# A change to a kernel

A Trainium2 kernel in raw Bass. Each change is traced through the code before it is run; then its result is given, and at the end why.

## The inputs

From the reference program:

~~~python
D_MODEL = 1024
BATCH = 1
SEQ = 256
DEPTH = 1
DEC_BATCH = 8
DEC_SEQ = 1
PAST_LEN = 1024
PAGE_SIZE = 128
POOL_WINDOWS = (2, 4, 8, 16)
N_POOL_GROUPS = len(POOL_WINDOWS)
POOL_GROUP_DIM = D_MODEL // 8
D_POOL = N_POOL_GROUPS * POOL_GROUP_DIM
POOL_STATE_LEN = max(POOL_WINDOWS) - 1
HEAD_DIM = 64
N_HEADS = D_MODEL // 128
D_ATT = N_HEADS * HEAD_DIM
Q_BLOCK = 128
FORGET_BIAS_INIT = 3.0
N_BRANCHES = 2
D_IN = D_POOL + 3 * D_ATT + N_HEADS + N_BRANCHES * D_MODEL
N_EXPERT_GROUPS = 4
EXPERTS_PER_GROUP = 8
N_EXPERTS = N_EXPERT_GROUPS * EXPERTS_PER_GROUP
TOP_K_IN_GROUP = 2
D_EXPERT = D_MODEL // 2
RMS_EPS = 1e-6
kernel_name = 'hybrid_pool_fox_hmoe_step'
~~~

The reference program's inputs, by name, type and shape:

~~~text
x_prompt: float32 [1, 256, 1024]
x_sample: float32 [8, 1, 1024]
cache_k: float32 [1, 80, 128, 8, 64]
cache_v: float32 [1, 80, 128, 8, 64]
cache_logf: float32 [1, 80, 128, 8]
state_pool: float32 [1, 8, 15, 512]
page_table: int32 [8, 8]
norm_mix: float32 [1, 1024]
w_in: float32 [1, 1024, 4104]
b_forget: float32 [1, 8]
w_pool: float32 [1, 4, 128, 128]
pool_scale: float32 [1, 512]
w_up_pool: float32 [1, 512, 1024]
w_up_att: float32 [1, 512, 1024]
w_out: float32 [1, 1024, 1024]
norm_ffn: float32 [1, 1024]
w_router_group: float32 [1, 1024, 4]
b_router_group: float32 [1, 4]
w_router_expert: float32 [1, 4, 1024, 8]
b_router_expert: float32 [1, 4, 8]
w_gate: float32 [1, 32, 1024, 512]
w_up: float32 [1, 32, 1024, 512]
w_down: float32 [1, 32, 512, 1024]
norm_final: float32 [1024]
~~~

## The kernel

This version passes the check below. Parts that the changes do not touch are left out, as marked.

~~~python
import numpy as np
import concourse.bass as bass
from concourse import mybir
from contextlib import ExitStack
F32 = mybir.dt.float32
I32 = mybir.dt.int32
ALU = mybir.AluOpType
ACT = mybir.ActivationFunctionType
AX = mybir.AxisListType
P = 128
D = 1024
DK = D // P
SEQ = 256
PB = SEQ // P
NS = 8
TOK = SEQ + NS
TPAD = SEQ + 32
HEADS, HD = 8, 64
DC = HEADS * HD
CC = DC // P
# ... lines 21 to 26 left out
PAD = 16
F2 = 64 + 8
GROUPS, PER_GROUP = 4, 8
EXPERTS = GROUPS * PER_GROUP
FE = 512
FC = FE // P
EPS = 1e-6
QSCALE = HD ** -0.5
BIG = 1e30
C_U, C_Q, C_K, C_V = 0, 1, 2, 3
# ... lines 37 to 39 left out
GPS = DC // P
CAP = 32
RANKS = 288
# ... lines 43 to 51 left out
def constants():
# ... lines 53 to 64 left out
        "sum8": sum8,
# ... lines 66 to 78 stand in the diff
        "own": (p[:, None] % 32 == np.arange(HEADS)[None, :]) * 1.0,
        "token": np.arange(3)[None, :] * P + p[:, None] * 1.0,
# ... lines 81 to 87 left out
def moe_constants():
# ... lines 89 to 92 left out
    return {
        "rank": np.tile(np.arange(1, RANKS + 1) * 1.0, (P, 1)),
# ... lines 95 to 97 left out
def columns(parts):
    at, out = 0, {}
# ... lines 100 to 103 left out
def build(nc, t):
    early, late, poolc, _ = constants()
    (ce, ne), (cl, nl), (cp, np_), (cm, nm) = columns(early), columns(late), columns(poolc), columns(moe_constants())
    ctx = ExitStack()
    with ctx:
        def sb(name, shape, dt=F32):
            return ctx.enter_context(nc.sbuf_tensor(name, shape, dt))
        def sem(name):
            return ctx.enter_context(nc.semaphore(name))
        ring = sb("ring", [P, RING * SLOT + P])
        x9 = sb("x9", [P, SLOT])
# ... lines 115 to 134 left out
        sqmoe = x9[:, 3 * D:4 * D]
        hT = sb("hT", [P, DK, TPAD])
        cea = sb("cea", [P, ne])
        cla = sb("cla", [P, nl])
        E = {n: cea[:, a:b] for n, (a, b) in ce.items()}
        L = {n: cla[:, a:b] for n, (a, b) in cl.items()}
        ident = E["ident"]
        nmix = sb("nmix", [P, DK])
# ... lines 143 to 157 stand in the diff
        stat = sb("stat", [P, 32])
# ... lines 159 to 165 stand in the diff
        NFRONT = 7150
        front = sb("front", [P, NFRONT])
        at = [0]
# ... lines 169 to 201 left out
        sqout2 = slot[6][:, 0:D]
        h2 = carve(3 * D, 0).rearrange("p (b n) -> p b n", b=3)
# ... lines 204 to 209 stand in the diff
        hE = carve(P).rearrange("p (c g s) -> p c g s", c=2, g=2)
# ... lines 211 to 217 left out
        pw = carve(3 * 2).rearrange("p (b i) -> p b i", b=3)
# ... lines 219 to 224 left out
        def temp(n):
# ... lines 226 to 235 stand in the diff
        selS = temp(3 * 2 * CAP).rearrange("p (b c s) -> p b c s", b=3, c=2)
        lst = temp(1)
        selE = part[:, 0:3 * 2 * 2 * EXPERTS].rearrange("p (b c i e) -> p b c i e", b=3, c=2, i=2)
        normf = temp(D)
        blkI = sb("blkI", [1, 1 + 2 * MAXOVER], I32)
        psum = ctx.enter_context(nc.psum_tensor("bank", [P, 8 * 512], F32))
        bank = [psum[:, i * 512:(i + 1) * 512] for i in range(8)]
        BIG0, BIG1, PART, SUM, QB, CHAIN, SCORES, TR = range(8)
        PAIR, PAIRT = (SCORES, QB), (TR, SUM)
        XBANK = (BIG0, BIG1, SCORES, TR)
        GATHER, GATEUP, TDOWN, SACC, ACC = BIG0, PART, SUM, BIG1, QB
        acc = psum[:, ACC * 512:(ACC + 4) * 512].rearrange("p (q b n) -> p q b n", q=4, b=2)
        filled = [sem(f"bank{i}_filled") for i in range(8)]
        taken = [sem(f"bank{i}_taken") for i in range(8)]
# ... lines 250 to 278 left out
        last_step, where, before = [-1] * FRONT, {}, {}
# ... lines 280 to 300 left out
        def assign(b, *label):
            if b is None:
                b = (BIG0, BIG1)[big[0] % 2]
# ... lines 304 to 310 stand in the diff
            elif step == "nat":
                assign(CHAIN, "natS", a)
# ... lines 313 to 337 left out
            elif step == "out":
                for half in range(2):
                    assign((PART, QB)[half], "opart", half), assign(SUM, "osum", half)
                for i in range(4):
                    assign((BIG0, BIG1, SCORES, TR)[i], "out", i)
            elif step == "norm":
# ... lines 344 to 350 stand in the diff
            sem(n) for n in ("x_sample_in", "x_prompt_in", "early_consts_in", "late_consts_in", "norm_mix_in", "forget_weights_in",
                             "page_index_in", "pool_weights_in", "router_in", "norm_final_in", "page_forgets_in"))
        out_tok, out_pool, out_y = sem("prompt_rows_written"), sem("outputs_written_by_pool"), sem("y_written")
# ... lines 354 to 359 stand in the diff
            "forget_logits_ready", "forget_exp", "forget_exp_plus_one", "forget_ln", "log_forget_ready", "page_forgets_summed"))
        s_ridx = sem("run_index_ready")
        s_xTs, in_bf = sem("x_sample_transposed"), sem("forget_bias_in")
        s_sqd, s_xT, s_rB, s_rootB, s_hT, s_diag, s_pif, s_pi, s_zero = (sem(n) for n in (
# ... lines 364 to 373 left out
        s_rr, s_slots, s_lst, s_blk, s_wr = (sem(n) for n in (
# ... lines 375 to 395 left out
        ident8 = ident[0:NS, 0:NS]
        BLOCKS = ((2, NS), (0, P), (1, P))
        BLOCKS_AT = 6
        def count_full(*label):
            b, n = turn[label]
            return filled[b], n + 1
        def count_taken(*label):
            b, n = turn[label]
            return taken[b], n + 1
# ... lines 405 to 426 left out
        block = ctx.enter_context(nc.Block())
        @block.sync
        def _(sp):
# ... lines 430 to 432 left out
            for kind, a in LOADS:
# ... lines 434 to 441 left out
                if kind == "w" and a in (1, 2):
                    ks = slice(DK // 2 * (a - 1), DK // 2 * a)
# ... lines 444 to 451 left out
            for n, q in enumerate(FREED):
                if q < FRONT:
                    sp.wait_ge(*count_used([i for i in STREAM if where[i] == q][-1]))
                elif q == 6:
                    sp.wait_ge(*count_full("pv", CC - 1))
                    sp.wait_ge(out_tok, 16 * 3)
                elif q == 7:
                    sp.wait_ge(*count_full("merge", DK - 1))
                elif q == 8:
                    sp.wait_ge(s_merge, DK)
                else:
                    sp.wait_ge(s_inj, 1)
                load_matrix(sp, *ORDER[n], q)
            def slot_used(n):
                e, m = ORDER[n - NSLOT]
                sp.wait_ge(s_gu if m < 2 else s_dn, e + 1)
            for n in range(NSLOT, len(ORDER)):
# ... lines 469 to 473 left out
                elif m == 0:
                    slot_used(n + 1)
                    for half in range(2):
                        for gu_half in range(2):
                            src = t[("w_gate", "w_up")[gu_half]][0, LAST].rearrange("(p k) f -> p k f", p=P)
                            ks = slice(4 * half, 4 * half + 4)
# ... lines 480 to 503 left out
        def _(pool):
            g = nc.gpsimd
            links = [0]
            def link(ins):
                links[0] += 1
                ins.then_inc(l_pool, 1)
                pool.wait_ge(l_pool, links[0])
# ... lines 511 to 529 left out
            for i, (step, a) in enumerate(PLAN):
# ... lines 531 to 536 left out
                elif step == "nat" and a in (C_K, C_V):
# ... lines 538 to 540 left out
                    for b in range(PB):
                        pool.wait_ge(*count_taken("nat", a, b))
# ... lines 543 to 549 stand in the diff
                    link(g.tensor_tensor(winA[:, 2:, now], winB[:, 1:, now], winB[:, 1:, PAD - 4:PAD - 4 + SEQ], ALU.add))
                    link(g.tensor_tensor(winB[:, 2, now], winA[:, 3, now], winA[:, 3, PAD - 8:PAD - 8 + SEQ], ALU.add))
                elif step == "psum":
                    pool.wait_ge(*count_full("forgetT"))
# ... lines 554 to 561 left out
                    g.dma_start(t["new_pool_prompt"][0, 0], unew[0:PLEN]).then_inc(out_tok, 16)
# ... lines 563 to 571 stand in the diff
            act.dma_start(pidx[:], t["page_table"].rearrange("b j -> j b"), allow_slow_non_contiguous=True).then_inc(in_pidx, 16)
# ... lines 573 to 577 left out
            def full(*label):
                act.wait_ge(*count_full(*label))
                return bank[turn[label][0]]
            links = [0]
            def link(ins):
                links[0] += 1
                ins.then_inc(l_act, 1)
                act.wait_ge(l_act, links[0])
            squared = [0]
            def mean_square(b, n, out):
                if squared[0]:
                    act.wait_ge(s_sq, squared[0])
                squared[0] += 1
                s.activation(out[0:n, :], x[0:n, b, :], ACT.Square, scale=D ** -0.5, accum_out=rowsq[0:n, b]).then_inc(s_sq, 1)
            def square_root(blocks, count):
                act.wait_ge(s_sq, count)
                s.activation(root[:, blocks], rowsq[:, blocks], ACT.Sqrt, bias=eps).then_inc(s_rt, 1)
# ... lines 595 to 602 left out
            s.copy(rootB, bank[CHAIN][:, 0:TOK]).then_inc(s_rootB, 1)
            def late_loads():
                act.dma_start(cla[:], t["c_late"]).then_inc(in_cl, 16)
# ... lines 606 to 618 stand in the diff
                    a, n = a // CC, a % CC
                    scale = QSCALE if a == C_Q else 1.0
# ... lines 621 to 682 left out
                elif step == "out":
# ... lines 684 to 688 left out
                    for half in range(2):
                        src = full("opart", half)
                        act.wait_ge(filled[SUM], turn["osum", half][1])
                        s.copy(part[:], src[:]).then_inc(taken[turn["opart", half][0]], 1)
                elif step == "norm":
# ... lines 694 to 709 stand in the diff
                    s.activation(warm, eps, ACT.Exp)
# ... lines 711 to 734 left out
            s.activation(sqend[:, 0:QUART], bank[SACC][:, 0:QUART], ACT.Square, scale=D ** -0.5, accum_out=rowsq[:, 2]).then_inc(s_sq, 1)
            act.wait_ge(s_comb, n_later + EXPERTS)
            for half in range(2):
# ... lines 738 to 748 stand in the diff
            for q in range(2, 4):
                act.dma_start(y_s[q], yq[q * CAP:q * CAP + NS]).then_inc(out_ys, 16)
        @block.vector
        def _(dve):
            v = nc.vector
            links = [0]
            def link(ins):
                links[0] += 1
                ins.then_inc(l_dve, 1)
                dve.wait_ge(l_dve, links[0])
            def full(*label):
                dve.wait_ge(*count_full(*label))
                return bank[turn[label][0]]
# ... lines 762 to 768 left out
            def roots(blocks, squares, count):
                a, r, t2 = rowsq[:, blocks], root[:, blocks], rowt[:, blocks]
                dve.wait_ge(s_sq, squares)
                dve.wait_ge(s_rt, count)
                link(v.tensor_scalar(a, a, EPS, -0.5, ALU.add, ALU.mult))
                link(v.reciprocal(r, r))
                link(v.tensor_tensor(t2, r, r, ALU.mult))
                link(v.tensor_tensor(t2, t2, a, ALU.mult))
                return v.scalar_tensor_tensor(r, t2, 1.5, r, ALU.add, ALU.mult)
# ... lines 778 to 794 stand in the diff
            dve.wait_ge(in_ce, 16)
            v.tensor_scalar(ridx[:], bank[SUM][:, 0:NS], float(RUNS), E["row"], ALU.mult, ALU.add).then_inc(s_ridx, 1)
# ... lines 797 to 802 left out
            for b, n in BLOCKS:
                ins = v.tensor_scalar(diag[0:n, b, 0:n], ident[0:n, 0:n], root[0:n, b], None, ALU.mult)
# ... lines 805 to 818 left out
            def run_plan():
                for step, a in PLAN:
# ... lines 821 to 861 left out
                    elif step == "sprod":
                        dve.wait_ge(*count_taken("proj", C_K, CC - 1))
                        link(v.memset(prod, 0.0))
                        for f in range(2):
                            r = slice(HD * f, HD * f + HD)
                            ins = v.tensor_tensor(prod[r, f], sT[r, C_Q], sT[r, C_K], ALU.mult)
                        ins.then_inc(s_prod2, 1)
                    elif step == "snew":
                        v.tensor_copy(scs[:, :, PAGES].rearrange("p b (c f) -> p b c f", f=2),
                                      full("snew")[:, 0:NS * HEADS].rearrange("p (f c b) -> p b c f", f=2, c=CC)).then_inc(taken[CHAIN], 1)
                    elif step == "pool":
                        src = full("pool")
# ... lines 874 to 880 stand in the diff
                        dve.wait_ge(s_qb[b % 2], 16 * (b // 2) + 16)
                        v.tensor_tensor(ks, ks, qb[:, b % 2].unsqueeze(1).to_broadcast([P, 2, DC]), ALU.mult).then_inc(s_kprod, 1)
                        dve.wait_ge(s_kprod, a + 1)
                        v.tensor_reduce(scs[:, b, 2 * pair:2 * pair + 2], ks.rearrange("p j (h d) -> p j h d", h=HEADS), AX.X, ALU.add).then_inc(s_kused, 1)
# ... lines 885 to 895 left out
                    elif step == "dsums":
                        dve.wait_ge(s_pex, 1)
                        v.tensor_reduce(sums, scs[:, :, 0:PAGES].rearrange("p b j h -> p b h j"), AX.X, ALU.add).then_inc(s_psm, 1)
                        for f in range(2):
                            r = slice(HD * f, HD * f + HD)
                            ins = v.tensor_tensor(prod[r, 0], sT[r, C_V], pnew.rearrange("p b (c f) -> p f c b", f=2)[r, f], ALU.mult)
# ... lines 902 to 919 left out
                            v.scalar_tensor_tensor(pr[:, 0:P], src[:, 0:P], cq[:, 0, hh:hh + 1], L["mask"][:, P:2 * P], ALU.add, ALU.add)
                            v.scalar_tensor_tensor(pr[:, P:3 * P], src[:, P:3 * P], cq[:, 1, hh:hh + 1], L["mask"], ALU.add, ALU.add).then_inc(taken[PAIR[f]], 1)
# ... lines 922 to 933 left out
                        v.scalar_tensor_tensor(gates[:, a], gates[:, a], 1.0, full("up", a)[:, 0:TOK], ALU.add, ALU.mult).then_inc(taken[turn["up", a][0]], 1)
# ... lines 935 to 943 left out
                            v.scalar_tensor_tensor(xs, full("osum", half)[0:NS], 0.5, xs, ALU.mult, ALU.add).then_inc(taken[SUM], 1)
                            add_out(half)
                    elif step == "norm":
                        dve.wait_ge(s_merge, DK)
                        dve.wait_ge(out_pool, 16 * 6)
                        dve.wait_ge(out_tok, 16 * 3)
# ... lines 950 to 966 stand in the diff
                link(v.tensor_reduce(top, values, AX.X, ALU.max))
                link(v.tensor_tensor(scratch, values, top.to_broadcast([P, 3, n]), ALU.is_equal))
                link(v.tensor_tensor(scratch, scratch, L["first"][:, EXPERTS - n:].unsqueeze(1).to_broadcast([P, 3, n]), ALU.mult))
                link(v.tensor_reduce(r_top, scratch, AX.X, ALU.max))
                link(v.tensor_tensor(out, scratch, r_top.to_broadcast([P, 3, n]), ALU.is_equal))
# ... lines 972 to 977 left out
            def turned(n):
                dve.wait_ge(s_xt, n + 1)
                for c in range(2):
                    ins = v.tensor_tensor(xgT[:, c], bank[GATHER][:, c * P:(c + 1) * P].rearrange("p (g s) -> p g s", g=4),
                                          nq[:, c].unsqueeze(2).to_broadcast([P, 4, CAP]), ALU.mult)
# ... lines 983 to 1005 stand in the diff
# ... lines 1006 to 1014 left out
                for c, e in enumerate((e1, e2)):
                    link(v.tensor_tensor(ra, e, rankp, ALU.mult))
                    link(v.tensor_reduce(rank[:, :, c], ra, AX.X, ALU.add))
# ... lines 1018 to 1026 stand in the diff
                v.tensor_tensor(over.rearrange("p (e j) -> p e j", j=8), src[:, 2 * EXPERTS:3 * EXPERTS].unsqueeze(2).to_broadcast([P, EXPERTS, 8]),
                                L["block"].unsqueeze(1).to_broadcast([P, EXPERTS, 8]), ALU.is_gt).then_inc(taken[PART], 1)
            def list_blocks():
                dve.wait_ge(*count_taken("tables"))
# ... lines 1031 to 1078 left out
            def later_block(r):
# ... lines 1080 to 1091 left out
                gate_up(r + EXPERTS)
# ... lines 1093 to 1099 stand in the diff
            dve.wait_ge(s_comb, n_later + EXPERTS)
            ysq = yst.rearrange("p b (q n) -> p q b n", q=4)
# ... lines 1102 to 1116 stand in the diff
            v.scalar_tensor_tensor(yq, bank[SACC][:, 0:QUART], root[:, 2], normq, ALU.mult, ALU.mult).then_inc(s_fin, 1)
        @block.tensor
        def _(pe):
            m = nc.tensor
            def free(*label):
                b, n = turn[label]
# ... lines 1123 to 1140 stand in the diff
                pe.wait_ge(*count_taken("osum", 1))
                pe.wait_ge(*count_taken("datt", NS - 1))
                for i in range(len(TPOSE)):
                    pe.wait_ge(*count_taken("hT", i))
                for q in range(4):
                    m.matmul(bank[ACC + q], ident, x[:, 0:PB, q * QUART:(q + 1) * QUART], start=True, stop=False, skip_group_check=True)
                for g in range(4):
                    last = m.matmul(bank[SACC][CAP * g:CAP * (g + 1), 0:QUART], ident[0:NS, 0:CAP], x[0:NS, 2, g * QUART:(g + 1) * QUART],
                                    start=True, stop=False, skip_group_check=True)
                last.then_inc(s_inj, 1)
# ... lines 1151 to 1192 left out
            def keep_warm(b, n):
                m.matmul(bank[b][:, 0:n * P], ident, ident.unsqueeze(1).to_broadcast([P, n, P]), start=True, stop=True, skip_group_check=True)
# ... lines 1195 to 1206 stand in the diff
            m.matmul(bank[PART], wf[0:1, 0, HEADS:HEADS + 1].to_broadcast([1, P]), ones[0:1].unsqueeze(1).to_broadcast([1, 4, P]), start=True, stop=True)
# ... lines 1208 to 1227 left out
            for step, a in PLAN:
# ... lines 1229 to 1238 left out
                elif step == "nat":
# ... lines 1240 to 1252 left out
                    elif a == C_U:
                        out = free("last")
                        for n in range(CC):
# ... lines 1256 to 1265 stand in the diff
                    m.matmul(out[:, 0:NS * HEADS], ones, prod.rearrange("p f c b -> p (f c b)"), start=True, stop=True).then_inc(filled[CHAIN], 1)
# ... lines 1267 to 1375 left out
                elif step == "out":
                    w = [wait_loaded(pe, "out", i).rearrange("p (k n) -> p k n", k=CC) for i in range(2)]
                    for half in range(2):
# ... lines 1379 to 1383 left out
                        last.then_inc(filled[turn["opart", half][0]], 1)
                    for i in range(2 * PB):
# ... lines 1386 to 1432 stand in the diff
                    turn_tokens(0)
# ... lines 1434 to 1485 left out
            def later_block(r):
# ... lines 1487 to 1493 stand in the diff
                pe.wait_ge(s_xgT, r + (EXPERTS + 1))
# ... lines 1495 to 1499 left out
                pe.wait_ge(s_slot[later_home[2]], 16 * r + (later_base[2] + 16))
# ... lines 1501 to 1507 stand in the diff
        "w_pool", "pool_scale", "w_up_pool", "w_up_att", "w_out", "norm_ffn", "w_router_group", "b_router_group",
# ... lines 1509 to 1527 left out
~~~

## The check

Each version is built for the chip and then run in the instruction-level simulator with its race detector on. The run must end, and the outputs must be finite and agree with the reference within bounds. A version can fail by a data race, a semaphore race, a deadlock, NaN or inf, wrong values, a read of memory that it has not written, or a refusal by the build. The simulator fills memory that was never written with NaN and refuses most reads of bytes that still belong to an earlier tile.

## Change 1, to the kernel above

~~~diff
--- before.py
+++ after.py
@@ -66,13 +66,10 @@
     }
     mask = np.zeros((P, 2 * P))
     mask[:, P:] = np.where(t <= s, 0.0, -BIG)
-    valid = np.ones((P, 3))
-    valid[NS:, 2] = 0
     late = {
         "later": (s > t),
         "earlier": (s < t),
         "mask": mask,
-        "valid": valid,
         "first": np.tile(np.arange(EXPERTS, 0, -1.0), (P, 1)),
         "block": np.tile(np.arange(1, 9) * float(CAP), (P, 1)),
         "part": p[:, None] * 1.0,
@@ -143,15 +140,15 @@
         nffn = sb("nffn", [P, DK])
         ones = sb("ones", [P, P])[:]
         wf = sb("wf", [P, DK, 32])
-        wre = sb("wre", [P, GROUPS, DK * PER_GROUP])
-        wrg = sb("wrg", [P, DK * GROUPS])
+        blocks = sb("blocks", [P, 256])
         wr = sb("wr", [P, DK, EXPERTS + GROUPS])
-        br = sb("br", [EXPERTS + GROUPS, 1])
+        br = blocks[:, 0:EXPERTS + GROUPS]
         bf = sb("bf", [F2, 1])
-        pscale = sb("pscale", [P, CC])
+        scales = sb("scales", [P, CC + DK])
+        pscale, nffnK = scales[:, 0:CC], scales[:, CC:]
         pidx = sb("pidx", [PAGES, NS], I32)
         pidf = sb("pidf", [PAGES, NS])
-        psrow = sb("psrow", [CC, P])
+        psrow = sb("psrow", [CC + DK, P])
         ridx = sb("ridx", [P, NS], I32)
         part = sb("part", [P, DC])
         rootB = part[:, 0:TOK]
@@ -159,7 +156,7 @@
         hmax, hsum, hinv = (stat[:, i:i + 4].rearrange("p (f b) -> p f b", f=2) for i in (0, 4, 8))
         nmax = stat[0:NS * HEADS, 12:13]
         rs4 = stat[:, 16:20].rearrange("p (b h) -> p b h", b=PB)
-        eps, warm = stat[:, 20:21], stat[:, 21:22]
+        eps, warm, halfsq, halfroot = stat[:, 20:21], stat[:, 21:22], stat[:, 22:24], stat[:, 24:25]
         rowsq = sb("rowsq", [P, 3, 1])
         root = sb("root", [P, 3, 1])
         rowt = sb("rowt", [P, 3, 1])
@@ -204,6 +201,7 @@
         xg = carve(QUART)
         xgT = carve(QUART).rearrange("p (c g s) -> p c g s", c=2, g=4)
         sel = carve(2 * 3 * CAP).rearrange("p (i b n) -> p i b n", i=2, b=3)
+        xT1 = front[:, at[0]:at[0] + D].rearrange("p (k t) -> p k t", k=DK)
         back = carve(2 * SROW).rearrange("p (i n) -> p i n", i=2)
         gu = carve(QUART)
         sg = carve(P).rearrange("p (c g s) -> p c g s", c=2, g=2)
@@ -226,10 +224,10 @@
             used[0] += n
             assert used[0] <= DK * TPAD
             return hTf[:, used[0] - n:used[0]]
-        lgT = temp(3 * P)
         lg = temp(3 * 36).rearrange("p (b n) -> p b n", b=3)
-        ra, em, e1, e2, rr = (temp(3 * 32).rearrange("p (b n) -> p b n", b=3) for _ in range(5))
-        cs, over, ones8 = wre[:].rearrange("p g n -> p (g n)"), wf[:].rearrange("p k n -> p (k n)"), L["mask"]
+        ra, e1, e2, rr = (temp(3 * 32).rearrange("p (b n) -> p b n", b=3) for _ in range(4))
+        em8, first8, top8, ra8 = (temp(3 * 8).rearrange("p (b n) -> p b n", b=3) for _ in range(4))
+        cs, over, ones8 = blocks[:], wf[:].rearrange("p k n -> p (k n)"), L["mask"]
         r_gm, r_m1, r_m2, r_top, r_gs, r_ts, tex = (temp(3).unsqueeze(2) for _ in range(7))
         r_oh, r_t4, gex = (temp(3 * GROUPS).rearrange("p (b n) -> p b n", b=3) for _ in range(3))
         rank = temp(6).rearrange("p (b c) -> p b c", b=3)
@@ -304,7 +302,8 @@
                 big[0] += 1
             turn[label] = (b, fills[b])
             fills[b] += 1
-        TPOSE = [(QB, 2, 0), (BIG0, 0, 0), (BIG1, 0, 1), (SCORES, 1, 0), (TR, 1, 1)]
+        TPOSE = [(QB, 2, range(DK)), (BIG0, 0, range(4)), (BIG1, 0, range(4, 8)), (SCORES, 1, range(4)), (TR, 1, range(4, 6)), (BIG0, 1, range(6, 8))]
+        rows_of = (P, P, NS)
         for step, a in PLAN:
             if step == "proj":
                 assign(None, "proj", a // CC, a % CC)
@@ -344,7 +343,7 @@
                 for i, (b, _, _) in enumerate(TPOSE):
                     assign(b, "hT", i)
             elif step == "route":
-                assign(PART, "logits"), assign(SUM, "logitsT"), assign(BIG0, "ranks"), assign(PART, "tables")
+                assign(PART, "logits"), assign(SUM, "logits0"), assign(BIG0, "ranks"), assign(PART, "tables")
         s_slot = [sem(f"slot{i}_loaded") for i in range(NSLOT)]
         s_pages = [sem(f"slot{i}_pages_loaded") for i in range(FRONT)]
         in_xs, in_xp, in_ce, in_cl, in_nm, in_wf, in_pidx, in_pool, in_route, in_nf, in_lfp = (
@@ -354,6 +353,7 @@
         l_dve = sem("dve_link")
         s_rt, s_half, s_prod, s_smp = (sem(n) for n in ("square_roots_ready", "first_half_squared", "half_products_ready", "sample_rows_combined"))
         out_ys = sem("y_sample_written")
+        s_hsum, s_h2 = sem("half_squares_summed"), sem("second_rows_normalised")
         s_fin2, s_rsum = sem("second_block_ready"), sem("row_squares_summed")
         s_sq, l_act, s_h, s_pad = sem("mean_squares_ready"), sem("act_link"), sem("rows_normalised"), sem("pads_set")
         s_fz, s_fexp, s_fw, s_fln, s_lf, s_lfd = (sem(n) for n in (
@@ -543,7 +543,7 @@
                     g.dma_start(t[f"new_{k}_prompt"][0, 0].rearrange("(b p) h d -> p b (h d)", p=P), tok[:, a - C_K]).then_inc(out_tok, 16)
                 elif step == "psum" and a == 0:
                     pool.wait_ge(*count_taken("proj", C_U, CC - 1))
-                    pool.wait_ge(in_pool, 16 * 4)
+                    pool.wait_ge(in_pool, 16 * 5)
                     link(g.tensor_tensor(winA[:, :, now], uP[:, :, now], uP[:, :, PAD - 1:PAD - 1 + SEQ], ALU.add))
                     link(g.tensor_tensor(winB[:, :, now], winA[:, 1:, now], winA[:, 1:, PAD - 2:PAD - 2 + SEQ], ALU.add))
                 elif step == "psum" and a == 1:
@@ -563,9 +563,9 @@
                     pool.wait_ge(*count_taken("natS", C_U))
                     g.dma_start(t["new_pool_sample"][0, :, PLEN - 1, :], samp[96:96 + NS]).then_inc(out_pool, 16)
                     g.dma_start(t["new_pool_sample"][0, :, 0:PLEN - 1, :], t["state_pool"][0, :, 1:PLEN, :]).then_inc(out_pool, 16)
-                    pool.wait_ge(in_route, 16 * 5)
-                    g.tensor_copy(wr[:, :, 0:EXPERTS].rearrange("p k (g e) -> p k g e", g=GROUPS), wre[:].rearrange("p g (k e) -> p k g e", k=DK)).then_inc(s_wr, 1)
-                    g.tensor_copy(wr[:, :, EXPERTS:], wrg[:].rearrange("p (k g) -> p k g", k=DK)).then_inc(s_wr, 1)
+                    pool.wait_ge(in_route, 16 * (GROUPS + 4))
+                    pool.wait_ge(*count_taken("pool"))
+                    g.tensor_tensor(wr[:], wr[:], nffnK.unsqueeze(2).to_broadcast([P, DK, EXPERTS + GROUPS]), ALU.mult).then_inc(s_wr, 1)
         @block.scalar
         def _(act):
             s = nc.scalar
@@ -606,13 +606,15 @@
                 act.dma_start(cpa[:], t["c_pool"]).then_inc(in_pool, 16)
                 act.dma_start(state[0:NS * PLEN, :], t["state_pool"][0].rearrange("b j n -> (b j) n")).then_inc(in_pool, 16)
                 act.dma_start(wpool[:], t["w_pool"][0].rearrange("g p n -> p g n")).then_inc(in_pool, 16)
-                act.dma_start(psrow[:], t["pool_scale"][0].rearrange("(g p) -> g p", p=P)).then_inc(in_pool, 16)
+                act.dma_start(psrow[0:CC], t["pool_scale"][0].rearrange("(g p) -> g p", p=P)).then_inc(in_pool, 16)
+                act.dma_start(psrow[CC:], t["norm_ffn"][0].rearrange("(k p) -> k p", p=P)).then_inc(in_pool, 16)
             def router_loads():
                 act.dma_start(nffn[:], t["norm_ffn"][0].rearrange("(p k) -> p k", p=P)).then_inc(in_route, 16)
-                act.dma_start(wre[:], t["w_router_expert"][0].rearrange("g (p k) e -> p g (k e)", p=P)).then_inc(in_route, 16)
-                act.dma_start(wrg[:], t["w_router_group"][0].rearrange("(p k) g -> p (k g)", p=P)).then_inc(in_route, 16)
-                act.dma_start(br[0:EXPERTS], t["b_router_expert"][0].rearrange("g (e o) -> (g e) o", o=1)).then_inc(in_route, 16)
-                act.dma_start(br[EXPERTS:EXPERTS + GROUPS], t["b_router_group"].rearrange("o n -> n o")).then_inc(in_route, 16)
+                for g in range(GROUPS):
+                    act.dma_start(wr[:, :, g * PER_GROUP:(g + 1) * PER_GROUP], t["w_router_expert"][0, g].rearrange("(k p) e -> p k e", p=P)).then_inc(in_route, 16)
+                act.dma_start(wr[:, :, EXPERTS:], t["w_router_group"][0].rearrange("(k p) g -> p k g", p=P)).then_inc(in_route, 16)
+                act.dma_start(br[:, 0:EXPERTS], t["b_router_expert"][0].rearrange("g e -> (g e)").partition_broadcast(P)).then_inc(in_route, 16)
+                act.dma_start(br[:, EXPERTS:], t["b_router_group"].rearrange("o n -> (o n)").partition_broadcast(P)).then_inc(in_route, 16)
             late_loads()
             for step, a in PLAN:
                 if step == "proj":
@@ -694,16 +696,27 @@
                     act.wait_ge(out_tok, 16 * 3)
                     act.wait_ge(s_pad, 7)
                     s.activation(warm, eps, ACT.Sqrt)
-                    for i, (b, n) in enumerate(BLOCKS):
-                        if b == 2:
-                            act.wait_ge(*count_taken("osum", 1))
-                            act.wait_ge(*count_full("up", DK - 1))
+                    act.wait_ge(*count_taken("osum", 1))
+                    mean_square(2, NS, sqmoe)
+                    for i in range(2):
+                        act.wait_ge(*count_taken("out", i))
+                    mean_square(0, P, sqmoe)
+                    square_root(slice(0, 3, 2), 4)
+                    for half in range(2):
+                        s.copy(hT[:, 4 * half:4 * half + 4, 0:P], full("hT", 1 + half)[:].rearrange("p (k t) -> p k t", k=4)).then_inc(taken[TPOSE[1 + half][0]], 1)
+                    s.copy(hT[:, :, SEQ:TOK], full("hT", 0)[:, 0:DK * NS].rearrange("p (k t) -> p k t", k=DK)).then_inc(taken[TPOSE[0][0]], 1)
+                    for half in range(2):
+                        act.wait_ge(*count_taken("out", 2 + half))
+                        act.wait_ge(s_sq, 4 + half)
+                        s.activation(sqmoe[:, 0:512], x[:, 1, half * 512:(half + 1) * 512], ACT.Square, scale=D ** -0.5, accum_out=halfsq[:, half:half + 1]).then_inc(s_sq, 1)
+                        if half == 0:
+                            s.copy(xT1[:, 0:4], full("hT", 3)[:].rearrange("p (k t) -> p k t", k=4)).then_inc(taken[TPOSE[3][0]], 1)
                         else:
-                            act.wait_ge(*count_taken("out", 2 * b))
-                            act.wait_ge(*count_taken("out", 2 * b + 1))
-                        mean_square(b, n, sqmoe)
-                        if b != 2:
-                            square_root(slice(0, 3, 2) if b == 0 else slice(1, 2), 4 + b)
+                            s.copy(xT1[:, 6:8], full("hT", 5)[:, 0:256].rearrange("p (k t) -> p k t", k=2)).then_inc(taken[TPOSE[5][0]], 1)
+                    act.wait_ge(s_hsum, 1)
+                    s.activation(root[:, 1], rowsq[:, 1], ACT.Sqrt, bias=eps).then_inc(s_rt, 1)
+                    act.wait_ge(s_hsum, 2)
+                    s.activation(h2[:, 1].rearrange("t (k p) -> t p k", k=DK), x[:, 1].rearrange("t (p k) -> t p k", k=DK), ACT.Copy, scale=root[:, 1]).then_inc(s_h2, 1)
                 elif step == "route":
                     act.wait_ge(s_inj, 1)
                     act.dma_start(normf, t["norm_final"].partition_broadcast(P)).then_inc(in_nf, 16)
@@ -738,11 +751,11 @@
                 if half:
                     act.wait_ge(s_prod, 1)
                 for b in range(PB):
-                    act.wait_ge(s_sq, 6 + 2 * half + b)
+                    act.wait_ge(s_sq, 7 + 2 * half + b)
                     s.activation(sqend[:, 0:512].rearrange("p (q n) -> p q n", q=2), acc[:, 2 * half:2 * half + 2, b], ACT.Square, scale=D ** -0.5,
                                  accum_out=rs4[:, b, half:half + 1]).then_inc(s_sq, 1)
             act.wait_ge(s_rsum, 2)
-            square_root(slice(0, 3), 10)
+            square_root(slice(0, 3), 11)
             act.wait_ge(s_rsum, 3)
             s.activation(yst[:, 1], yst[:, 1], ACT.Copy, scale=root[:, 1]).then_inc(s_fin2, 1)
             act.wait_ge(s_fin, 2)
@@ -778,17 +791,6 @@
             def normalise(b, n):
                 v.tensor_scalar(h2[0:n, b].rearrange("t (k p) -> t p k", k=DK), x[0:n, b].rearrange("t (p k) -> t p k", k=DK), root[0:n, b], None,
                                 ALU.mult).then_inc(s_h, 1)
-            def transposed(banks):
-                for i in banks:
-                    k, b, half = TPOSE[i]
-                    src = full("hT", i)
-                    if b == 2:
-                        v.tensor_tensor(hT[:, :, SEQ:TOK], src[:, 0:DK * NS].rearrange("p (k t) -> p k t", k=DK),
-                                        nffn[:].unsqueeze(2).to_broadcast([P, DK, NS]), ALU.mult).then_inc(taken[k], 1)
-                    else:
-                        ks = slice(4 * half, 4 * half + 4)
-                        v.tensor_tensor(hT[:, ks, b * P:(b + 1) * P], src[:].rearrange("p (k t) -> p k t", k=4),
-                                        nffn[:, ks].unsqueeze(2).to_broadcast([P, 4, P]), ALU.mult).then_inc(taken[k], 1)
             dve.wait_ge(in_pidx, 16)
             v.tensor_copy(pidf[:], pidx[:]).then_inc(s_pif, 1)
             dve.wait_ge(s_pi, 1)
@@ -874,7 +876,7 @@
                         for n in range(CC):
                             ins = v.scalar_tensor_tensor(pooledT[:, n, SEQ:TOK], sT[:, C_U, n], 1.0 / WINDOWS[n] - 1.0, src[:, n * NS:(n + 1) * NS], ALU.mult, ALU.add)
                         ins.then_inc(s_spool, 1)
-                        v.tensor_copy(pscale[:], src[:, CC * NS:CC * NS + CC]).then_inc(taken[QB], 1)
+                        v.tensor_copy(scales[:], src[:, CC * NS:CC * NS + CC + DK]).then_inc(taken[QB], 1)
                     elif step == "keys":
                         b, pair = a // 4, a % 4
                         ks = wait_loaded(dve, "K", b).rearrange("p (j n) -> p j n", j=PAGES)[:, 2 * pair:2 * pair + 2]
@@ -950,17 +952,28 @@
                         link(roots(slice(0, 3, 2), 4, 2))
                         normalise(2, NS)
                         normalise(0, P)
-                        dve.wait_ge(in_route, 16 * 5)
+                        dve.wait_ge(in_route, 16 * (GROUPS + 4))
                         add_out(2)
                         add_out(3)
-                        for half in range(2):
-                            dve.wait_ge(*count_full("opart", half))
-                        for i in range(2 * PB):
-                            dve.wait_ge(*count_full("out", i))
-                        transposed(range(3))
-                        link(roots(slice(1, 2), 5, 3))
-                        normalise(1, P)
-                        transposed(range(3, 5))
+                        src = full("hT", 4)
+                        v.tensor_copy(xT1[:, 4:6], src[:, 0:256].rearrange("p (k t) -> p k t", k=2)).then_inc(taken[TPOSE[4][0]], 1)
+                        dve.wait_ge(s_sq, 6)
+                        v.tensor_tensor(rowsq[:, 1], halfsq[:, 0:1], halfsq[:, 1:2], ALU.add).then_inc(s_hsum, 1)
+                        dve.wait_ge(s_hsum, 1)
+                        link(v.tensor_scalar(halfroot, rowsq[:, 1], EPS, -0.5, ALU.add, ALU.mult))
+                        src = full("logits0")
+                        link(v.memset(lg[:, 2], 0.0))
+                        for b, at in ((0, 0), (2, 36)):
+                            n = rows_of[b]
+                            ins = v.scalar_tensor_tensor(lg[0:n, b], src[0:n, at:at + 36], root[0:n, b], br[0:n], ALU.mult, ALU.add)
+                        ins.then_inc(taken[SUM], 1)
+                        a, r, t2 = halfroot, root[:, 1], rowt[:, 1]
+                        dve.wait_ge(s_rt, 3)
+                        link(v.reciprocal(r, r))
+                        link(v.tensor_tensor(t2, r, r, ALU.mult))
+                        link(v.tensor_tensor(t2, t2, a, ALU.mult))
+                        v.scalar_tensor_tensor(r, t2, 1.5, r, ALU.add, ALU.mult).then_inc(s_hsum, 1)
+                        dve.wait_ge(s_hsum, 2)
                     elif step == "route":
                         route()
             def first_of_equals(out, values, top, n, scratch):
@@ -983,23 +996,26 @@
                 ins.then_inc(s_xgT, 1)
             def route():
                 src = full("logits")
-                link(v.memset(lgT[0:36, TOK:3 * P], 0.0))
-                v.tensor_scalar(lgT[0:36, 0:TOK], src[0:36, 0:TOK], br[:, 0:1], None, ALU.add).then_inc(taken[PART], 1)
+                v.scalar_tensor_tensor(lg[:, 1], src[:, 0:36], root[:, 1], br[:], ALU.mult, ALU.add).then_inc(taken[PART], 1)
                 link(v.memset(wE, 0.0))
-                v.tensor_copy(lg, full("logitsT")[:, 0:3 * 36].rearrange("p (b n) -> p b n", b=3)).then_inc(taken[SUM], 1)
-                dve.wait_ge(*count_taken("logitsT"))
+                dve.wait_ge(*count_taken("logits"))
                 grp = lg[:, :, EXPERTS:]
                 first_of_equals(r_oh, grp, r_gm, GROUPS, r_t4)
                 v.tensor_tensor(gex, grp, r_gm.to_broadcast([P, 3, GROUPS]), ALU.subtract).then_inc(s_gsh, 1)
-                link(v.tensor_scalar(r_oh, r_oh, BIG, -BIG, ALU.mult, ALU.add))
-                link(v.tensor_tensor(em.rearrange("p b (g e) -> p b g e", g=GROUPS), lg[:, :, 0:EXPERTS].rearrange("p b (g e) -> p b g e", g=GROUPS),
-                                     r_oh.unsqueeze(3).to_broadcast([P, 3, GROUPS, PER_GROUP]), ALU.add))
-                first_of_equals(e1, em, r_m1, EXPERTS, ra)
-                link(v.scalar_tensor_tensor(em, e1, -2 * BIG, em, ALU.mult, ALU.add))
-                first_of_equals(e2, em, r_m2, EXPERTS, ra)
-                link(v.tensor_tensor(rr, e1, e2, ALU.add))
-                v.tensor_tensor(rr, rr, L["valid"].unsqueeze(2).to_broadcast([P, 3, EXPERTS]), ALU.mult).then_inc(s_rr, 1)
+                by_group = r_oh.unsqueeze(3).to_broadcast([P, 3, GROUPS, PER_GROUP])
+                link(v.tensor_tensor(ra.rearrange("p b (g e) -> p b g e", g=GROUPS), lg[:, :, 0:EXPERTS].rearrange("p b (g e) -> p b g e", g=GROUPS), by_group, ALU.mult))
+                link(v.tensor_reduce(em8, ra.rearrange("p b (g e) -> p b e g", g=GROUPS), AX.X, ALU.add))
+                first_of_equals(first8, em8, r_m1, PER_GROUP, ra8)
+                link(v.scalar_tensor_tensor(em8, first8, -2 * BIG, em8, ALU.mult, ALU.add))
+                first_of_equals(top8, em8, r_m2, PER_GROUP, ra8)
+                link(v.tensor_tensor(ra8, first8, top8, ALU.add))
+                def spread(out, chosen):
+                    return v.tensor_tensor(out.rearrange("p b (g e) -> p b g e", g=GROUPS), by_group,
+                                           chosen.unsqueeze(2).to_broadcast([P, 3, GROUPS, PER_GROUP]), ALU.mult)
+                spread(rr, ra8).then_inc(s_rr, 1)
                 v.tensor_tensor(tex, r_m2, r_m1, ALU.subtract).then_inc(s_tsh, 1)
+                spread(e1, first8)
+                link(spread(e2, top8))
                 dve.wait_ge(in_moe, 16)
                 v.scalar_tensor_tensor(rankp, full("ranks")[:, 0:96].rearrange("p (b n) -> p b n", b=3), 1.0, rr, ALU.add, ALU.mult).then_inc(taken[BIG0], 1)
                 dve.wait_ge(*count_taken("ranks"))
@@ -1018,9 +1034,10 @@
                     v.tensor_tensor(selE[:, :, c, 0], e, L["token"].unsqueeze(2).to_broadcast([P, 3, EXPERTS]), ALU.mult)
                     link(v.tensor_tensor(selE[:, :, c, 1], e, wts[:, c].unsqueeze(2).to_broadcast([P, 3, EXPERTS]), ALU.mult))
                     link(v.tensor_tensor(wE, wE, selE[:, :, c, 1], ALU.add))
+                    if c == 0:
+                        turned(0)
                 v.tensor_tensor(selS, M["rank"][:, 0:CAP].unsqueeze(1).unsqueeze(1).to_broadcast([P, 3, 2, CAP]),
                                 rank.unsqueeze(3).to_broadcast([P, 3, 2, CAP]), ALU.is_equal).then_inc(s_slots, 1)
-                turned(0)
             def slot_table():
                 src = full("tables")
                 link(v.tensor_copy(tabs, src[:, 0:2 * EXPERTS]))
@@ -1093,7 +1110,7 @@
                 hidden(r + EXPERTS)
                 rows(r + EXPERTS, 0)
             n_later = later_blocks(dve, later_block)
-            dve.wait_ge(s_sq, 5)
+            dve.wait_ge(s_sq, 6)
             v.memset(rowsq[:], 1.0).then_inc(s_pad, 1)
             dve.wait_ge(in_nf, 16)
             dve.wait_ge(in_nq, 16 * 4)
@@ -1102,15 +1119,15 @@
             nfq = normf.rearrange("p (q n) -> p q n", q=4)
             for half in (1, 0):
                 if half == 0:
-                    dve.wait_ge(s_sq, 8)
+                    dve.wait_ge(s_sq, 9)
                 qs = slice(2 * half, 2 * half + 2)
                 v.tensor_tensor(ysq[:, qs], acc[:, qs], nfq[:, qs].unsqueeze(2).to_broadcast([P, 2, PB, QUART]), ALU.mult).then_inc(s_prod, 1)
             dve.wait_ge(s_ssum, 1)
             v.tensor_copy(rowsq[:, 2], bank[GATEUP][:, 0:1]).then_inc(s_rsum, 1)
-            dve.wait_ge(s_sq, 10)
+            dve.wait_ge(s_sq, 11)
             v.tensor_tensor(rowsq[:, 0:2], rs4[:, :, 0:1], rs4[:, :, 1:2], ALU.add).then_inc(s_rsum, 1)
             dve.wait_ge(s_rsum, 2)
-            roots(slice(0, 3), 10, 4).then_inc(s_rsum, 1)
+            roots(slice(0, 3), 11, 4).then_inc(s_rsum, 1)
             dve.wait_ge(s_rsum, 3)
             dve.wait_ge(s_prod, 2)
             v.tensor_scalar(yst[:, 0], yst[:, 0], root[:, 0], None, ALU.mult).then_inc(s_fin, 1)
@@ -1123,18 +1140,15 @@
                 if n:
                     pe.wait_ge(taken[b], n)
                 return bank[b]
-            def transposes(banks):
-                for i in banks:
-                    k, b, half = TPOSE[i]
-                    out = free("hT", i)
-                    pe.wait_ge(s_h, (1, 2, 3)[(2, 0, 1).index(b)])
-                    if b == 2:
-                        for c in range(DK):
-                            last = m.transpose(out[:, c * NS:(c + 1) * NS], h2[0:NS, 2, c * P:(c + 1) * P], ident8)
-                    else:
-                        for c in range(4):
-                            last = m.transpose(out[:, c * P:(c + 1) * P], h2[:, b, (4 * half + c) * P:(4 * half + c + 1) * P], ident)
-                    last.then_inc(filled[k], 1)
+            def transposes(i):
+                k, b, chunks = TPOSE[i]
+                out = free("hT", i)
+                pe.wait_ge(*(count_taken("osum", 1) if b == 2 else count_taken("out", 2 * b + chunks[0] // 4)))
+                n = rows_of[b]
+                for c in chunks:
+                    at = c - chunks[0]
+                    last = m.transpose(out[:, at * n:(at + 1) * n], x[0:n, b, c * P:(c + 1) * P], ident[0:n, 0:n])
+                last.then_inc(filled[k], 1)
             def inject():
                 for i in range(2 * PB):
                     pe.wait_ge(*count_taken("out", i))
@@ -1195,12 +1209,12 @@
             def list_slots():
                 out = free("tables")
                 for c in range(3):
-                    m.matmul(out[:, 2 * EXPERTS:3 * EXPERTS], ones, rr[:, c], start=c == 0, stop=c == 2)
+                    m.matmul(out[:, 2 * EXPERTS:3 * EXPERTS], ones[0:rows_of[c]], rr[0:rows_of[c], c], start=c == 0, stop=c == 2)
                 pe.wait_ge(s_slots, 1)
                 pairs = [(b, c) for b in range(3) for c in range(2)]
                 for q in range(4):
                     for b, c in pairs:
-                        last = m.matmul(out[CAP * q:CAP * (q + 1), 0:2 * EXPERTS], selS[:, b, c], selE[:, b, c].rearrange("p i e -> p (i e)"),
+                        last = m.matmul(out[CAP * q:CAP * (q + 1), 0:2 * EXPERTS], selS[0:rows_of[b], b, c], selE[0:rows_of[b], b, c].rearrange("p i e -> p (i e)"),
                                         start=(b, c) == pairs[0], stop=(b, c) == pairs[-1])
                 last.then_inc(filled[PART], 1)
             pe.wait_ge(s_pad, 4)
@@ -1256,10 +1270,10 @@
                             last = m.transpose(out[0:PLEN, n * P:(n + 1) * P], uP[:, n, PAD + SEQ - PLEN:], ident)
                         last.then_inc(filled[SCORES], 1)
                         out = free("pool")
-                        pe.wait_ge(in_pool, 16 * 4)
+                        pe.wait_ge(in_pool, 16 * 5)
                         for n in range(CC):
                             m.matmul(out[:, n * NS:(n + 1) * NS], state[0:NS * PLEN, n * P:(n + 1) * P], C["state"][0:NS * PLEN, n], start=True, stop=True)
-                        m.transpose(out[:, CC * NS:CC * NS + CC], psrow[:], ident[0:CC, 0:CC]).then_inc(filled[QB], 1)
+                        m.transpose(out[:, CC * NS:CC * NS + CC + DK], psrow[:], ident[0:CC + DK, 0:CC + DK]).then_inc(filled[QB], 1)
                 elif step == "snew":
                     out = free("snew")
                     pe.wait_ge(s_prod2, 1)
@@ -1386,47 +1400,55 @@
                         out = free("out", i)
                         b, half = i // 2, i % 2
                         for k in range(DK):
+                            if (i, k) == (3, 4):
+                                transposes(3)
                             last = m.matmul(out[:], hT[:, k, b * P:(b + 1) * P], w[k // CC][:, k % CC, half * 512:(half + 1) * 512], start=k == 0, stop=k == DK - 1)
                         last.then_inc(filled[turn["out", i][0]], 1)
                         if i < 2:
                             out = free("osum", i)
                             pe.wait_ge(*count_taken("opart", i))
                             m.matmul(out[0:NS, :], E["sum8"][:, 0:NS], part[:], start=True, stop=True).then_inc(filled[SUM], 1)
+                        if i == 2:
+                            for block in range(1, 3):
+                                transposes(block)
+                            transposes(0)
                 elif step == "norm":
-                    transposes(range(3))
-                    out = free("logits")
-                    pe.wait_ge(s_wr, 2)
-                    for i in range(3):
+                    out, out0 = free("logits"), free("logits0")
+                    pe.wait_ge(s_wr, 1)
+                    for i in range(1, 3):
                         pe.wait_ge(*count_taken("hT", i))
-                    for cols in (slice(0, P), slice(SEQ, TOK)):
-                        for k in range(DK):
-                            m.matmul(out[0:36, cols], wr[:, k], hT[:, k, cols], start=k == 0, stop=k == DK - 1)
-                    transposes(range(3, 5))
+                    for k in range(DK):
+                        m.matmul(out0[:, 0:36], hT[:, k, 0:P], wr[:, k], start=k == 0, stop=k == DK - 1)
+                    pe.wait_ge(*count_taken("hT", 0))
+                    for k in range(DK):
+                        last = m.matmul(out0[0:NS, 36:72], hT[:, k, SEQ:TOK], wr[:, k], start=k == 0, stop=k == DK - 1)
+                    last.then_inc(filled[SUM], 1)
+                    transposes(4)
+                    transposes(5)
+                    pe.wait_ge(*count_taken("hT", 3))
+                    for k in range(4):
+                        m.matmul(out[:, 0:36], xT1[:, k], wr[:, k], start=k == 0, stop=False)
+                    for i in range(4, 6):
+                        pe.wait_ge(*count_taken("hT", i))
+                    for k in range(4, DK):
+                        last = m.matmul(out[:, 0:36], xT1[:, k], wr[:, k], start=False, stop=k == DK - 1)
+                    last.then_inc(filled[PART], 1)
+                elif step == "route":
                     pe.wait_ge(*count_taken("datt", NS - 1))
                     keep_warm(CHAIN, 4)
-                    for i in range(3, 5):
-                        pe.wait_ge(*count_taken("hT", i))
-                    for k in range(DK):
-                        last = m.matmul(out[0:36, P:SEQ], wr[:, k], hT[:, k, P:SEQ], start=k == 0, stop=k == DK - 1)
-                    last.then_inc(filled[PART], 1)
-                    keep_warm(CHAIN, 4)
-                elif step == "route":
-                    out = free("logitsT")
+                    inject()
                     pe.wait_ge(*count_taken("logits"))
-                    for b in range(3):
-                        last = m.transpose(out[:, 36 * b:36 * b + 36], lgT[0:36, b * P:(b + 1) * P], ident[0:36, 0:36])
-                    last.then_inc(filled[SUM], 1)
-                    inject()
                     keep_warm(PART, 4)
-                    keep_warm(PART, 2)
                     out = free("ranks")
                     pe.wait_ge(s_rr, 1)
                     for b in range(3):
                         for c in range(b + 1):
-                            last = m.matmul(out[:, 32 * b:32 * b + 32], L["earlier"] if c == b else ones, rr[:, c], start=c == 0, stop=c == b)
+                            last = m.matmul(out[:, 32 * b:32 * b + 32], (L["earlier"] if c == b else ones)[0:rows_of[c]], rr[0:rows_of[c], c], start=c == 0, stop=c == b)
                     last.then_inc(filled[BIG0], 1)
                     keep_warm(PART, 2)
                     pe.wait_ge(*count_taken("ranks"))
+                    pe.wait_ge(s_h, 2)
+                    pe.wait_ge(s_h2, 1)
                     pe.wait_ge(s_sel, 1)
                     gather(0)
                     keep_warm(PART, 2)
@@ -1487,7 +1509,7 @@
                 pe.wait_ge(s_sel2, r + 1)
                 for q in range(4):
                     for b in range(3):
-                        last = m.matmul(bank[TDOWN][CAP * q:CAP * (q + 1), 0:2], sel[:, 0, b], pw[:, b], start=b == 0, stop=b == 2)
+                        last = m.matmul(bank[TDOWN][CAP * q:CAP * (q + 1), 0:2], sel[0:rows_of[b], 0, b], pw[0:rows_of[b], b], start=b == 0, stop=b == 2)
                 last.then_inc(s_tab, 1)
                 gather(0)
                 turn_tokens(r + EXPERTS)
@@ -1501,7 +1523,7 @@
                 down(later_home[2], range(FC)).then_inc(s_dn, 1)
                 combine(r + EXPERTS, 0)
             n_later = later_blocks(pe, later_block)
-            pe.wait_ge(s_sq, 6)
+            pe.wait_ge(s_sq, 7)
             pe.wait_ge(s_gusb, n_later + EXPERTS)
             m.matmul(bank[GATEUP][:, 0:1], M["same"], rowsq[:, 2], start=True, stop=True).then_inc(s_ssum, 1)
 _INS = ["x_prompt", "x_sample", "cache_k", "cache_v", "cache_logf", "state_pool", "page_table", "norm_mix", "w_in", "b_forget",
~~~

### Trace

1. The hunks in order.
 - Constants: `valid` is dropped.
 - Buffers: `wre` and `wrg` go; `blocks` [128,256] arrives, with `br` and `cs` inside it. `scales` and `psrow` widen by DK. `halfsq` and `halfroot` are cut from `stat`; `xT1` overlays `front`.
 - Temps: `lgT` and `em` go, four 8-wide temps arrive.
 - `TPOSE`: six entries, BIG0 twice. `logitsT` becomes `logits0` on SUM. New semaphores `s_hsum`, `s_h2`.
 - Pool: `in_pool` 16*5, `in_route` 16*8, `wr` scaled in place.
 - ACT: new loads; norm rewritten; `s_sq` counts one higher.
 - DVE: `transposed` removed; new norm tail and route.
 - PE: transposes straight from `x`, row-major logits, `inject` moved earlier, row-limited matmuls, gather waits `s_h` 2 and `s_h2` 1.

2. Load counts. `in_pool` gets c_pool, state_pool, w_pool and two `psrow` loads, 5. `in_route` gets 1+4+1+2 = 8 = GROUPS+4. Both match. `psrow[CC+k,p]` holds norm_ffn[128k+p]; the 12-row transpose puts it in QB columns 32:44, and DVE copies them to `scales`. Pool waits `count_taken("pool")` before reading `nffnK`. `wr` is now laid out "(k p) e -> p k e", the same feature order as the transpose of `x[.., c*P:(c+1)*P]`. The values agree.

3. `s_sq`. `square_root(slice(0, 3, 2), 4)` waits for 4, which two squares in norm make. The halves wait 4 and 5 and make 5 and 6. SACC makes 7, which PE waits for; ACT's last four wait 7, 8, 9, 10 and reach 11; the final root waits 11. `s_rt` runs 2, 3, 4. Consistent.

4. Does the order of `out`, transposes and `add_out` deadlock? PE after i=2 needs taken out 0, out 1 and osum 1, which come from DVE's step "out". At (3,4), `transposes(3)` needs out 2 taken. `add_out(2)` follows `roots(slice(0, 3, 2), 4, 2)`, which needs only ACT's squares of blocks 2 and 0 and its square root of them. `transposes(4)` follows logits0, which needs ACT's copies of hT 1, 2, 0 and `s_wr`. DVE waits for hT 4 only after `add_out(3)`. `transposes(5)` needs BIG0 free of hT 1, copied by ACT. No cycle appears.

5. Overwrites of hT. ACT writes `hT[:, .., 0:P]` after the hT 1 and 2 fills, and PE issued those after out 0 and 1. The Trainium skill says MATMULs complete in program order, so those reads are done. The sample columns follow hT 0, after opart. The transposed copies do not rewrite block 1 columns, because `xT1` takes them. `lg` now starts at hT's first column; DVE writes it after `full("logits0")`, so PE's hT reads have ended.

6. `xT1` shares `front` with earlier tiles. The first write follows taken out 2, and DVE gives that only after `out_pool, 16 * 6` and `out_tok, 16 * 3`. Closed on the printed waits.

7. `sqmoe` in `x9` lost its wait on `count_full("up", DK - 1)`. ACT still waits `full("opart", half)`, issued on PE after the up matmuls. Order of completion on PE closes it.

8. Block 1 root. DVE writes `rowsq[:, 1]`, hsum 1; ACT takes the square root, `s_rt` 3; DVE refines using `halfroot`, hsum 2. ACT then runs `s.activation(h2[:, 1]..., x[:, 1]..., scale=root[:, 1]).then_inc(s_h2, 1)`. `root` is ordered. When may `x[:, 1]` be overwritten?

9. `inject` ends with `last.then_inc(s_inj, 1)`, and the sync engine does `sp.wait_ge(s_inj, 1)` then `load_matrix(sp, *ORDER[n], q)` for the q beyond 8. The buffer is `x9`, of exactly SLOT columns; `sqmoe` is its fourth D, leaving 3D for `x`'s three blocks. Gating that load on the last matmul read of `x` fits a slot that reuses `x9`. The definition of `x` and the slot list are left out, but these lines indicate it.

10. What orders ACT's h2 read before `s_inj`? `inject` waits for taken out 0..3, osum 1, datt 7 and hT 0..5. ACT's last contribution is hT 5, incremented by the `xT1[:, 6:8]` copy. After that copy ACT still waits hsum 1, takes the square root, waits hsum 2 and only then reads all of `x[:, 1]`. hsum 2 is DVE's last step of norm, and neither PE nor sync waits for it before `s_inj`. `wait_ge(s_h2, 1)` stands on PE after inject, just before the gather. Before the change, `normalise(1, P)` had to finish before the h2 transposes of block 1, hence before hT 3 and 4 and before inject. That edge has gone, and inject also moved ahead of `count_taken("logits")`.

11. Can another path order it? The sync loop's waits are `count_used`, pv, out_tok, merge, `s_merge` and `s_inj`, none after the h2 activation. ACT's own `s_inj` wait in route does not hold the sync DMA. The other reads are safe: DVE's normalise of blocks 2 and 0 precedes `add_out(2)`, and ACT's half squares precede the hT 5 copy. Only the h2 read of block 1 is open.

12. Route. `em8` sums group-masked logits, keeping the chosen group; `first` supplies weights 8..1; `spread` rebuilds 32 columns. Padding rows of `rr` are now nonzero, but ranks, counts, slot tables and `pw` use `rows_of`. `gather` and `combine` are left out. `br` is read before `cs` overwrites `blocks`. `logits0`'s two groups run one after the other on disjoint columns. No fault found.

13. Weighing: counts, layout and bank turns hold. The standing fault is the unordered pair of ACT's read of `x[:, 1]` for `h2` and the sync DMA into `x9` after `s_inj`. It rests on `x` being in `x9` and that slot being reloaded there, which the printed lines strongly suggest. The forecast is a data race in SBUF.

Verdict before the run: it fails with a data race (chance of passing: 24 in 100).

### Result

The version failed with a data race.

~~~text
RaceCondition: Single-core race (core 0)
WRITE(x9) without proper synchronization with prior op READ(x9) which is Activation instruction #153, but this WRITE is only synchronized with Activation instructions through #151. The current op is SDMA packets on HWDGE queue of SP (qSPDynamicHW) engines 0,1,2,3,4,5,6,7,8,9,10,11,12,13,14,15 (#26 on engine 0).
Prior Instruction I-772 : ACT Activation wait:S[half_squares_summed]>=2 out=[dt.float32@front_set+1024:[[7150, 128], [1, 128], [128, 8]]] in=[dt.float32@x9_set+1024:[[4096, 128], [1, 1024]], 0, dt.float32@root_set+1:[[3, 128], [1, 1]], 0] func=ActivationFunctionType.Copy  update:S[second_rows_normalised]++1
Current Instruction I-99 :  SP DMACopy wait:S[residual_injected]>=1 out=[dt.float32@x9_set:[[4096, 128], [1, 4096]]] in=[dt.float32@w_gate_set+1572864:[[4096, 128], [1, 4096]]] queue=qSPDynamicHW mode=Copy oob_is_err=True cce_op=AluOpType.bypass single_packet=False ant_dge_precooked=True  update:S[slot9_loaded]+=16
~~~

## Trying a fix

Step 10 found it. `I-772` is ACT's `s_h2` activation, Activation instruction #153, reading `x9_set+1024`; `I-99` is the SP load of `slot9_loaded`, which waits only `residual_injected>=1` and reaches ACT through #151. The load needs the `s_h2` count. Waiting on SP leaves `inject` where the change put it.

~~~diff
--- before.py
+++ after.py
@@ -462,4 +462,5 @@
                 else:
                     sp.wait_ge(s_inj, 1)
+                    sp.wait_ge(s_h2, 1)
                 load_matrix(sp, *ORDER[n], q)
             def slot_used(n):
~~~

The load into `x9` now starts after both the residual matmuls and the last ACT read of `x[:, 1]`. `s_h2` is raised once, and the chain through `s_hsum`, the logits and the transposes needs no load behind this wait, so no cycle appears. The remaining risk is a second fault behind the first, in the `xT1` overlay or in left-out uses of `blocks` and the temps. Chance of passing: 85 in 100.

The patched version passed the check.

The pass confirms that the `x9` load now follows the `h2` read, and that the added wait brings no deadlock in the simulator; the patched version was not run on a chip. The patch cures the fault. It gives up the overlap of that load with ACT's copy. The forecast's "no cycle appears" rested partly on the left-out `ORDER` and load lists.

## Why change 1 failed

The Trainium skill, in "Trainium Architecture — The Big Picture", states that the engines run in parallel and synchronize only through semaphores. So the waits in front of a load into a buffer must together cover the last read of the old data on each engine.

Before the change DVE wrote this `h2` in `normalise(1, P)`. PE waited for `s_h` 3 before it transposed `h2`, and `inject` waited for those hT banks, so `s_inj` covered the read.

A chip has the same gap, since the load can overwrite `x` with weights while ACT still reads it; how often is not run.

The trace in hindsight. Steps 8 to 11 decided it, and they hold. The counts of steps 2 and 3 hold on recounting: `s_sq` reaches 11, `in_pool` has 5 loads and `in_route` 8, and the scales stand in QB columns 32:44. Step 9 inferred from printed lines that `x` lies in `x9` and that the slot is reloaded; the message confirms both. Step 5's "after opart" and step 12's `gather` and `combine` rest on left-out lines. The patched version's pass settles the remaining deadlock and value doubts of steps 4 to 7 and 12 for the simulator only. The trace named no second fault, and the run showed none.

To carry over. When a change moves a reader of a buffer to another engine, or moves its wait past the signal that frees the buffer for a DMA reload, list every read of the old data and check that the waits in front of the reload together cover the last one on each engine. One semaphore need not cover them all: here `s_inj` and `s_h2` do so together.
